# A change to a kernel

A Trainium2 kernel in Tile for eight cores. Each change is traced through the code before it is run; then its result is given, and at the end why.

## The inputs

From the reference program:

~~~python
D_MODEL = 1024
BATCH = 1
SEQ = 128
DEPTH = 1
DEC_BATCH = 1
DEC_SEQ = 1024
PAST_LEN = 128
GRID_W = 64
N_DIR = 2
N_DN_HEADS = 8
DN_HEAD_DIM = 128
D_DN = N_DN_HEADS * DN_HEAD_DIM
D_RG = 1024
N_RG_BLOCKS = 8
RG_BLOCK = D_RG // N_RG_BLOCKS
D_MIX = D_DN + D_RG
CONV_W = 4
CONV_PAD_L = 2
CONV_PAD_R = CONV_W - 1 - CONV_PAD_L
CHUNK = 64
RG_C = 8.0
EPS = 1e-6
OFF_Z = 3 * D_DN
OFF_B = 4 * D_DN
OFF_A = OFF_B + N_DIR * N_DN_HEADS
OFF_RX = OFF_A + N_DIR * N_DN_HEADS
OFF_RG = OFF_RX + D_RG
D_IN = OFF_RG + D_RG
kernel_name = 'hybrid_deltanet_rglru_diffusion_step'
_drawn_inputs = setup_float32
def setup_float32(seed: int = 0) -> dict:
    key = jax.random.key(0)
    ks = jax.random.split(key, 23)
    f32 = jnp.float32
    nrm = lambda k, shape, s: s * jax.random.normal(k, shape, f32)
    L = DEPTH
    dt = jnp.exp(jax.random.uniform(ks[14], (L, N_DIR, N_DN_HEADS), f32, math.log(1e-3), math.log(1e-1)))
    u = jax.random.uniform(ks[22], (L, N_DIR, D_RG), f32, 0.9, 0.999)
    log_sig = jnp.log(u) / RG_C
    return {
        'x_prompt': nrm(ks[0], (BATCH, SEQ, D_MODEL), 1.0),
        'x_sample': nrm(ks[1], (DEC_BATCH, DEC_SEQ, D_MODEL), 1.0),
        'state_delta': nrm(ks[2], (DEC_BATCH, L, N_DIR, N_DN_HEADS, DN_HEAD_DIM, DN_HEAD_DIM), 0.3),
        'state_rglru': nrm(ks[3], (DEC_BATCH, L, N_DIR, D_RG), 0.5),
        'c': nrm(ks[4], (DEC_BATCH, D_MODEL), 1.0),
        'c_ctx': nrm(ks[5], (D_MODEL,), 1.0),
        'ada_w': nrm(ks[6], (L, D_MODEL, 3 * D_MODEL), D_MODEL ** -0.5),
        'ada_b': nrm(ks[7], (L, 3 * D_MODEL), 0.02),
        'pre_norm_w': 1.0 + nrm(ks[8], (L, D_MODEL), 0.02),
        'post_norm_w': 1.0 + nrm(ks[9], (L, D_MODEL), 0.02),
        'w_in': nrm(ks[10], (L, D_MODEL, D_IN), D_MODEL ** -0.5),
        'w_out': nrm(ks[11], (L, D_MIX, D_MODEL), D_MIX ** -0.5),
        'dn_conv_w': nrm(ks[12], (L, CONV_W, 3 * D_DN), CONV_W ** -0.5),
        'dn_a_log': jnp.log(jax.random.uniform(ks[13], (L, N_DIR, N_DN_HEADS), f32, 1.0, 16.0)),
        'dn_dt_bias': dt + jnp.log(-jnp.expm1(-dt)),
        'dn_norm_w': 1.0 + nrm(ks[15], (L, DN_HEAD_DIM), 0.02),
        'rg_conv_w': nrm(ks[16], (L, CONV_W, D_RG), CONV_W ** -0.5),
        'rg_conv_b': nrm(ks[17], (L, D_RG), 0.01),
        'rg_w_r': nrm(ks[18], (L, N_DIR, N_RG_BLOCKS, RG_BLOCK, RG_BLOCK), RG_BLOCK ** -0.5),
        'rg_b_r': nrm(ks[19], (L, N_DIR, D_RG), 0.01),
        'rg_w_i': nrm(ks[20], (L, N_DIR, N_RG_BLOCKS, RG_BLOCK, RG_BLOCK), RG_BLOCK ** -0.5),
        'rg_b_i': nrm(ks[21], (L, N_DIR, D_RG), 0.01),
        'rg_lam': log_sig - jnp.log(-jnp.expm1(log_sig)),
    }
def setup_float32(seed=0):
    import zlib
    import numpy as np
    out = dict(_drawn_inputs(seed))
    spreads = {}
    factors = {'state_delta': 4.599,
     'state_rglru': 5.957,
     'post_norm_w': 15.892,
     'dn_norm_w': 27.297,
     'rg_conv_b': 3.656,
     'rg_b_r': 44.057,
     'rg_b_i': 8.0}
    for name, (base, spread) in spreads.items():
        noise = np.random.default_rng([zlib.crc32(name.encode()), seed]).standard_normal(out[name].shape)
        drawn = base * np.exp(spread * noise) if base else spread * noise
        out[name] = __import__('jax').numpy.asarray(drawn.astype(out[name].dtype))
    for name, factor in factors.items():
        out[name] = (out[name] * factor).astype(out[name].dtype)
    return out
def setup_inputs():
    return {k: jnp.asarray(v).astype(jnp.bfloat16) for k, v in setup_float32(0).items()}
~~~

## The kernel

This version passes the check below. Parts that the changes do not touch are left out, as marked.

~~~python
import math
import ml_dtypes
import numpy as np
import concourse.bass as bass
from concourse import mybir
BF = mybir.dt.bfloat16
F32 = mybir.dt.float32
AF = mybir.ActivationFunctionType
ALU = mybir.AluOpType
C8 = ("core_a", "core_b", "hbm")
GROUPS = [list(range(8))]
EPS = 1e-6
LEVELS = (2, 4, 8, 16, 32, 64)
def input_shard_spec():
    return {
        "x_sample": (None, C8, None),
        "x_prompt": (None, C8, None),
        "state_delta": (None, None, None, C8, None, None),
        "state_rglru": (None, None, None, C8),
        "ada_w": (None, None, C8),
        "ada_b": (None, C8),
        "dn_a_log": (None, None, C8),
# ... lines 23 to 30 left out
    }
def _consts():
    i = np.arange(128)
    p, f = i[:, None], i[None, :]
# ... lines 35 to 59 left out
    return np.concatenate(arrs, 1).astype(ml_dtypes.bfloat16), off
def _pos():
    quarter = 256
    freqs = np.exp(-math.log(10000.0) * np.arange(quarter, dtype=np.float32) / quarter)
    ar = np.arange(16, dtype=np.float32)[:, None] * freqs[None]
    ac = np.arange(64, dtype=np.float32)[:, None] * freqs[None]
    row = np.concatenate([np.sin(ar), np.cos(ar)], 1)
    col = np.concatenate([np.sin(ac), np.cos(ac)], 1)
    rows = np.repeat(row, 64, 0).reshape(8, 128, 512).transpose(1, 0, 2)
    cols = np.concatenate([col, col], 0)
    return (np.ascontiguousarray(rows).astype(ml_dtypes.bfloat16), cols.astype(ml_dtypes.bfloat16))
def kernel(tc, ins, outs):
    nc = tc.nc
    V, S, G, T = nc.vector, nc.scalar, nc.gpsimd, nc.tensor
# ... lines 74 to 79 left out
    NCC = cnp.shape[1]
    from contextlib import ExitStack
    st = ExitStack()
    sb = st.enter_context(tc.sbuf_pool(name="sb", bufs=1))
    pm = st.enter_context(tc.psum_pool(name="pm", bufs=4))
    po = st.enter_context(tc.psum_pool(name="po", bufs=4))
    pos = [0]
    def alloc(name, shape, dt, at=None):
        size = int(np.prod(shape[1:])) * mybir.dt.size(dt)
        size = (size + 31) // 32 * 32
        if at is None:
            at = pos[0]
            pos[0] += size
        return sb.tile(shape, dt, name=name, offset=at)
    def ps(dt=F32, n=512):
        return pm.tile([128, n], dt, name="m", tag="m")
    def ts(dt=F32, n=512):
        return po.tile([128, n], dt, name="o", tag="o")
    e1 = pos[0]
    XG = [alloc("xg%d" % h, [128, 8, 576], BF) for h in range(2)]
    ADA = alloc("ada", [128, 8, 384], BF)
    PER = alloc("per", [128, 512], BF)
    PEC = alloc("pec", [128, 512], BF)
    XS = [alloc("xs%d" % h, [128, 4, 144], BF) for h in range(2)]
    pos[0] = e1 + 32768
    WO = alloc("wo", [128, 16, 1024], BF, at=e1)
    e2 = pos[0]
    HT = alloc("ht", [128, 8, 1152], BF)
    W = alloc("w", [128, 6, 8, 128], BF)
    WBA = alloc("wba", [128, 8, 32], BF)
    UW = alloc("uw", [128, 9, 2, 2, 128], BF, at=e2)
    AQ = alloc("aq", [128, 8, 4, 128], BF, at=e2 + 9216)
    AA = [alloc("aa%d" % d, [128, 1152], F32, at=e2 + 18432 + 4608 * d) for d in (0, 1)]
    e3 = pos[0]
    RAW = alloc("raw", [128, 4, 1158], BF)
    SQ = alloc("sq", [128, 2, 1152], BF)
    TR = [alloc("tr%d" % d, [128, 1152], F32, at=e3 + 4640 * d) for d in (0, 1)]
    TI = [alloc("ti%d" % d, [128, 1152], BF, at=e3 + 9280 + 2304 * d) for d in (0, 1)]
    RECV1 = alloc("recv1", [128, 8, 160], BF, at=e3)
    RECV2 = alloc("recv2", [128, 8, 128], BF, at=e3 + 2560)
    ID = alloc("id", [128, 128], BF)
    CN = alloc("cn", [128, NCC], BF)
    C = {n: CN[:, o:o + w] for n, (o, w) in coff.items()}
    C["ident"] = ID[:]
    CF = alloc("cf", [128, 5, 128], F32)
    KQ = alloc("kq", [128, 2, 1152], BF)
    VT = alloc("vt", [128, 1152], BF)
    ZS = alloc("zs", [128, 1152], BF)
    GS = alloc("gs", [128, 1152], BF)
    XF = alloc("xf", [128, 1152], BF)
    PA = alloc("pa", [32, 128], BF)
    PB = alloc("pb", [32, 128], BF)
    PC = alloc("pc", [4, 3, 128], BF)
    AB = alloc("ab", [1, 4], BF)
    X = alloc("x", [128, 1024], BF)
    XP = alloc("xp", [16, 1024], BF)
    WRI = alloc("wri", [128, 2, 2, 128], BF)
    ST = alloc("st", [128, 2, 9, 128], BF)
    r8 = "(k p) -> k p"
    Y_ = nc.sync
    poolord = tc.manual_schedule(engines={mybir.EngineType.Pool, mybir.EngineType.Activation, mybir.EngineType.PE,
                                          mybir.EngineType.SP})
    poolord.__enter__()
    S.dma_start(out=PEC[:], in_=pc_dram[:, :])
    Y_.dma_start(out=X[:], in_=ins["x_sample"][0])
    S.dma_start(out=ID[:], in_=c_dram[:, 0:128])
    Y_.dma_start(out=PER[:], in_=pr_dram[:, bass.ds(pid, 1), :].rearrange("p o c -> p (o c)"))
    G.dma_start(out=PA[0:8, :], in_=ins["c_ctx"][:].rearrange(r8, p=128))
    S.dma_start(out=PA[8:16, :], in_=ins["c"][0].rearrange(r8, p=128))
    Y_.dma_start(out=XP[:], in_=ins["x_prompt"][0])
    G.dma_start(out=PA[16:19, :], in_=ins["ada_b"][0].rearrange(r8, p=128))
    G.dma_start(out=PA[19:27, :], in_=ins["pre_norm_w"][0].rearrange(r8, p=128))
    Y_.dma_start(out=ADA[:], in_=ins["ada_w"][0].rearrange("(k p) c -> p k c", p=128))
    win = ins["w_in"][0]
    def wload(g):
        base = (1024, 0, 2048, 4128, 3072, 5152)[g]
        Y_.dma_start(out=W[:, g, :, :],
                     in_=win[:, base:base + 1024][:, bass.ds(pid * 128, 128)].rearrange("(k p) c -> p k c", p=128))
    Y_.dma_start(out=CN[:], in_=c_dram[:, :])
    Y_.dma_start(out=WBA[:], in_=win[:, 4096:4128].rearrange("(k p) c -> p k c", p=128))
    def loads1():
        Y_.dma_start(out=PC[:], in_=ins["dn_conv_w"][0].rearrange("t (g c) -> t g c", g=3)[:, :, bass.ds(pid * 128, 128)])
        Y_.dma_start(out=AB[:, 0:2], in_=ins["dn_a_log"][0].rearrange("d o -> o d"))
        Y_.dma_start(out=AB[:, 2:4], in_=ins["dn_dt_bias"][0].rearrange("d o -> o d"))
        Y_.dma_start(out=PB[0:4, :], in_=ins["rg_conv_w"][0])
        Y_.dma_start(out=PB[4:5, :], in_=ins["rg_conv_b"][:, :])
        Y_.dma_start(out=PB[5:7, :], in_=ins["rg_b_r"][0])
        Y_.dma_start(out=PB[7:9, :], in_=ins["rg_b_i"][0])
        Y_.dma_start(out=PB[9:11, :], in_=ins["rg_lam"][0])
        Y_.dma_start(out=PB[11:13, :], in_=ins["state_rglru"][0, 0])
        Y_.dma_start(out=PB[13:14, :], in_=ins["dn_norm_w"][:, :])
        Y_.dma_start(out=PB[14:22, :], in_=ins["post_norm_w"][0].rearrange(r8, p=128))
    def loads2():
        for g in (0, 1, 3, 2, 4, 5):
            wload(g)
        Y_.dma_start(out=WRI[:, 0], in_=ins["rg_w_r"][0, :, 0].rearrange("d k j -> k d j"))
        Y_.dma_start(out=WRI[:, 1], in_=ins["rg_w_i"][0, :, 0].rearrange("d k j -> k d j"))
        Y_.dma_start(out=ST[:, 0, 0, :], in_=ins["state_delta"][0, 0, 0, 0])
        Y_.dma_start(out=ST[:, 1, 7, :], in_=ins["state_delta"][0, 0, 1, 0])
        for q in range(4):
            kk = (8, 12, 0, 4)[q]
            Y_.dma_start(out=WO[:, kk:kk + 4, :],
                         in_=ins["w_out"][0, kk * 128:(kk + 4) * 128, :].rearrange("(k p) c -> p k c", p=128))
    NH = alloc("nh", [128, 12], F32)
    PH = alloc("ph", [128, 12], F32)
    V.memset(NH[:], -0.5)
    V.memset(PH[:], 0.5)
    BCON = alloc("bcon", [128, 2], F32)
    V.memset(BCON[:], 128.0 * EPS * EPS)
    PAc = alloc("pac", [128, 32], F32)
    SC = alloc("sc", [128, 2, 8], BF)
    MY = alloc("my", [128, 6], F32)
    MOD = alloc("mod", [128, 8, 6], F32)
    SS = alloc("ss", [128, 2], F32)
    RSTD = alloc("rstd", [128, 2], F32)
    JUNK = alloc("junk", [128, 1024], BF)
    DG = alloc("dg", [128, 144], BF)
    GRP = ((0, 4), (4, 8), (8, 9))
    e4 = pos[0]
    PBUF = {}
    for g, (a, b_) in enumerate(GRP):
        for b in LEVELS:
            PBUF[g, b] = alloc("pl%d_%d" % (g, b), [128, 2, b_ - a, 128], BF)
    V.memset(SS[:], 1.0)
    S.activation(RSTD[:, 0:1], SS[:, 0:1], AF.Silu)
    for lo, hi in ((0, 2), (1026, 1029), (1157, 1158)):
        G.memset(RAW[:, :, lo:hi], 0.0)
    V.tensor_tensor(X[:, 0:512], X[:, 0:512], PER[:], ALU.add)
    V.tensor_tensor(X[:, 512:1024], X[:, 512:1024], PEC[:], ALU.add)
    S.activation(JUNK[:], X[:], AF.Square, accum_out=SS[:, 0:1])
    S.activation(JUNK[0:16, :], XP[:], AF.Square, accum_out=SS[0:16, 1:2])
    for c, m in ((0, 128), (1, 16)):
        G.tensor_scalar(RSTD[0:m, c:c + 1], SS[0:m, c:c + 1], 1.0 / 1024, EPS, ALU.mult, ALU.add)
        G.tensor_tensor(RSTD[0:m, c:c + 1], RSTD[0:m, c:c + 1], NH[0:m, 0:1], ALU.pow)
    tpa = ps(BF, 1024)
    T.transpose(tpa[:, 0:27], PA[0:27, :], C["ident"][0:27, 0:27])
    S.activation(SC[:].rearrange("p a b -> p (a b)"), tpa[:, 0:16], AF.Silu)
    V.tensor_scalar(DG[:, 0:128], C["ident"], RSTD[:, 0:1], None, ALU.mult)
    V.tensor_scalar(DG[0:16, 128:144], C["ident"][0:16, 0:16], RSTD[0:16, 1:2], None, ALU.mult)
    ccx = tc.collective(replica_groups=GROUPS, shared_outs=[XG[0][:], XG[1][:], MOD[:]], sems=3)
    cc = ccx.__enter__()
    xincs = []
    def xsend(h):
        for kk in (0, 2):
            p = ps()
# ... lines 225 to 261 left out
    MODv = MOD[:].rearrange("p s (j a) -> p (s j) a", a=2)
    SCL = alloc("scl", [128, 8, 2], F32)
# ... lines 264 to 278 left out
    CW = alloc("cw", [128, 16], F32)
# ... lines 280 to 282 left out
    ABC = alloc("abc", [128, 4], F32)
# ... lines 284 to 286 left out
    PBc = alloc("pbc", [128, 24], F32)
    V.tensor_copy(PBc[:, 0:22], tpb[:, 0:22])
    V.tensor_copy(CW[:, 12:16], PBc[:, 0:4])
    CWG = (1, 0, 2, 3)
    CD = alloc("cd", [128, 4, 4, 128], BF)
    for r in range(4):
        for t in range(4):
            (V if r < 2 else G).tensor_scalar(CD[:, r, t, :], C["ident"], CW[:, CWG[r] * 4 + t:CWG[r] * 4 + t + 1],
                                              None, ALU.mult)
    for b in LEVELS:
        for g in range(3):
            if g or b > 4:
                G.memset(PBUF[g, b][:], 0.0)
    CH = ((0, 512), (512, 512), (1024, 128))
    def roff(t0):
        return t0 + 2 if t0 < 1024 else t0 + 5
    def proj(g, evac):
        for t0, n in CH:
            p = ps()
            for k in range(8):
                T.matmul(p[:, 0:n], W[:, g, k, :], HT[:, k, t0:t0 + n], start=(k == 0), stop=(k == 7))
            evac(p, t0, n)
    def raw_evac(r):
        def f(p, t0, n):
            o = RAW[:, r, roff(t0):roff(t0) + n]
            if r < 2 and (t0 // 512) % 2 == 0:
                V.tensor_copy(o, p[:, 0:n])
            else:
                S.copy(o, p[:, 0:n])
        return f
    def conv(r, evac, later=None):
        for t0, n in CH:
            p = ps()
            for t in range(4):
                o = roff(t0) - 2 + t
                T.matmul(p[:, 0:n], CD[:, r, t, :], RAW[:, r, o:o + n], start=(t == 0), stop=(t == 3))
            if later is None:
                evac(p, t0, n)
            else:
                later.append((p, t0, n))
    def ba():
        p = ps()
        T.matmul(p[:, 0:288], C["zeros"], CN[:, 0:288], start=True, stop=False, skip_group_check=True)
        for i in range(9):
            for k in range(8):
                T.matmul(p[:, i * 32:(i + 1) * 32], HT[:, k, i * 128:(i + 1) * 128], WBA[:, k, :],
                         start=False, stop=(k == 7), skip_group_check=True)
        return p
    pba = ba()
    BA = alloc("ba", [128, 9, 4], F32)
    V.tensor_copy(BA[:], pba[:, 0:288].rearrange("p (i g h) -> p i g h", g=4, h=8)[:, :, :, bass.ds(pid, 1)]
                  .rearrange("p i g o -> p i (g o)"))
    BE = alloc("be", [128, 9, 2], F32)
    GG = alloc("gg", [128, 9, 2], F32)
    t1 = alloc("t1", [128, 9, 2], F32)
    t2 = alloc("t2", [128, 9, 2], F32)
    NEA = alloc("nea", [128, 2], F32)
# ... lines 344 to 347 left out
    V.scalar_tensor_tensor(t2[:], t1[:], -1.0, t1[:], ALU.mult, ALU.min)
    S.activation(t2[:], t2[:], AF.Exp)
    S.activation(NEA[:], ABC[:, 0:2], AF.Exp)
    SPL = alloc("spl", [128, 4], F32)
    V.scalar_tensor_tensor(SPL[:, 0:2], PBc[:, 9:11], -1.0, PBc[:, 9:11], ALU.mult, ALU.min)
    S.activation(SPL[:, 0:2], SPL[:, 0:2], AF.Exp)
    S.activation(t2[:], t2[:], AF.Ln, bias=1.0)
    S.activation(SPL[:, 0:2], SPL[:, 0:2], AF.Ln, bias=1.0)
    V.scalar_tensor_tensor(t1[:], t1[:], 0.0, t2[:], ALU.max, ALU.add)
    V.scalar_tensor_tensor(GG[:], t1[:], -1.0, NEA[:].unsqueeze(1).broadcast_to([128, 9, 2]), ALU.mult, ALU.mult)
    HC = alloc("hc", [128, 4], F32)
    V.tensor_scalar(SPL[:, 2:4], PBc[:, 9:11], -1.0, 0.0, ALU.mult, ALU.max)
    V.tensor_tensor(SPL[:, 0:2], SPL[:, 0:2], SPL[:, 2:4], ALU.add)
    V.tensor_scalar(HC[:, 0:2], SPL[:, 0:2], -4.0, None, ALU.mult)
    V.tensor_scalar(HC[:, 2:4], SPL[:, 0:2], 2.0, None, ALU.mult)
    proj(0, raw_evac(0))
    kconv = []
    conv(0, None, kconv)
    pg = ts()
    for j, (m, d) in enumerate(((0, 0), (1, 0), (4, 0), (2, 1), (3, 1), (4, 1))):
        T.matmul(pg[:, j * 9:(j + 1) * 9], CF[:, m, :], GG[:, :, d], start=True, stop=True)
    EX = alloc("ex", [128, 6, 9], F32)
    S.activation(EX[:].rearrange("p a b -> p (a b)"), pg[:, 0:54], AF.Exp)
    e5 = pos[0]
    RG_ = alloc("rmat", [128, 2, 9, 128], BF)
    for d, m in ((0, "LE"), (1, "GE")):
        V.tensor_tensor(RG_[:, d], C[m].unsqueeze(1).broadcast_to([128, 9, 128]),
                        GG[:, :, d].unsqueeze(2).broadcast_to([128, 9, 128]), ALU.mult)
    D = alloc("d", [128, 9, 4, 128], BF)
    NA = alloc("na", [128, 2, 2, 9, 128], BF)
    def decay(i):
        p = ts()
        for d, (m, ng) in enumerate((("GT", "NEGF"), ("LT", "NEGB"))):
            o = d * 256
            T.matmul(p[:, o:o + 128], C["ident"], C[ng], start=True, stop=False)
            T.matmul(p[:, o:o + 128], C[m], RG_[:, d, i, :], start=False, stop=True)
            T.matmul(p[:, o + 128:o + 256], C["ones"], RG_[:, d, i, :], start=True, stop=True)
        S.activation(D[:, i].rearrange("p a c -> p (a c)"), p[:], AF.Exp)
    for i in range(9):
        decay(i)
    def silu_sq(p, t0, n):
        S.activation(KQ[:, 0, t0:t0 + n], p[:, 0:n], AF.Silu)
        S.activation(SQ[:, 0, t0:t0 + n], KQ[:, 0, t0:t0 + n], AF.Square)
    for a in kconv:
        silu_sq(*a)
    pss = ps()
    for i in range(9):
        T.matmul(pss[:, i:i + 1], SQ[:, 0, i * 128:(i + 1) * 128], C["ones"][:, 0:1], start=True, stop=True)
    SK = alloc("sk", [128, 9], F32)
    RK2 = alloc("rk2", [128, 9], F32)
    IK = alloc("ik", [128, 9], F32)
    GAM = alloc("gam", [128, 2, 9], F32)
    KDS = alloc("kds", [128, 2, 9], F32)
    NEG = alloc("neg", [128, 2, 9], F32)
    V.tensor_scalar(SK[:], pss[:, 0:9], EPS, None, ALU.add)
    V.reciprocal(RK2[:], SK[:])
    V.tensor_tensor(GAM[:], BE[:].rearrange("p i d -> p d i"), RK2[:].unsqueeze(1).broadcast_to([128, 2, 9]), ALU.mult)
    G.tensor_tensor(IK[:], SK[:], PH[:, 0:9], ALU.pow)
    poolord.__exit__(None, None, None)
    def gram_k(i):
        pk = ts()
        sl = slice(i * 128, (i + 1) * 128)
        T.matmul(pk[:, 0:128], KQ[:, 0, sl], KQ[:, 0, sl], start=True, stop=True)
        for d in (0, 1):
            V.scalar_tensor_tensor(NA[:, d, 0, i, :], pk[:, 0:128], GAM[:, d, i:i + 1], D[:, i, 2 * d, :],
                                   ALU.mult, ALU.mult)
    def gram_q(a, b_):
        n = b_ - a
        for d in (0, 1):
            G.tensor_tensor(D[:, a:b_, 2 * d, :], D[:, a:b_, 2 * d, :],
                            GAM[:, d, a:b_].unsqueeze(2).broadcast_to([128, n, 128]), ALU.mult)
        pk = ps()
        for i in range(a, b_):
            sl = slice(i * 128, (i + 1) * 128)
            T.matmul(pk[:, (i - a) * 128:(i - a + 1) * 128], KQ[:, 0, sl], KQ[:, 1, sl], start=True, stop=True)
        for d in (0, 1):
            V.tensor_tensor(NA[:, d, 1, a:b_, :], pk[:, 0:n * 128].rearrange("p (i c) -> p i c", c=128),
                            D[:, a:b_, 2 * d, :], ALU.mult)
    e6 = pos[0]
    XX = alloc("xx", [128, 2, 9, 128], BF)
    YY = alloc("yy", [128, 2, 9, 128], BF)
    def half(tile, a, n, b, own, w=9):
        ap = tile[:]
        off = a * 128 + (0 if own else b)
        ds_ = w * 128 + (b if own else -b)
        return bass.AP(ap.tensor, ap.offset + off, [ap.ap[0], [ds_, 2], [2 * b, n * 64 // b], [1, b]])
    def half1(tile, d, i, b, own):
        e = d if own else 1 - d
        return tile[:, d, i, :].rearrange("p (q two b) -> p q two b", two=2, b=b)[:, :, e, :]
    def tri_init(g):
        a, b_ = GRP[g]
        n = b_ - a
        V.tensor_tensor(YY[:, :, a:b_], NA[:, :, 0, a:b_, :],
                        C["M1"].rearrange("p (d c) -> p d c", d=2).unsqueeze(2).broadcast_to([128, 2, n, 128]), ALU.mult)
        V.tensor_tensor(YY[:, :, a:b_], YY[:, :, a:b_],
                        C["ident"].unsqueeze(1).unsqueeze(1).broadcast_to([128, 2, n, 128]), ALU.add)
        p = ts(BF, 1024)
        for d in (0, 1):
            for i in range(n):
                u = d * n + i
                T.transpose(p[:, u * 128:(u + 1) * 128], YY[:, d, a + i, :], C["ident"])
        S.copy(XX[:, :, a:b_], p[:, 0:2 * n * 128].rearrange("p (d i c) -> p d i c", d=2, c=128))
    def tri_p(g, b):
        a, b_ = GRP[g]
        n = b_ - a
        PL = PBUF[g, b]
        pp = ts()
        for d in (0, 1):
            for i in range(n):
                o = (d * n + i) * 64
                T.matmul(pp[:, o:o + 64].rearrange("p (q b) -> p q b", b=b), NA[:, d, 0, a + i, :],
                         half1(XX, d, a + i, b, True), start=True, stop=True)
        m = C["ML%d" % b].rearrange("p (d c) -> p d c", d=2).unsqueeze(2).broadcast_to([128, 2, n, 64])
        for d in (0, 1):
            V.tensor_tensor(PL[:, d, :, :].rearrange("p n (q two b) -> p n q two b", two=2, b=b)[:, :, :, d, :],
                            pp[:, d * n * 64:(d + 1) * n * 64].rearrange("p (n q b) -> p n q b", n=n, b=b),
                            C["ML%d" % b][:, d * 64:(d + 1) * 64].rearrange("p (q b) -> p q b", b=b)
                            .unsqueeze(1).broadcast_to([128, n, 64 // b, b]), ALU.mult)
    def tri_u(g, b):
        a, b_ = GRP[g]
        n = b_ - a
        PL = PBUF[g, b]
        flat = lambda t: t[:, 0:2 * n * 64].rearrange("p (d q b) -> p d q b", d=2, b=b)
        py = ts()
        T.matmul(flat(py), C["ident"], half(YY, a, n, b, False), start=True, stop=False, skip_group_check=True)
        for d in (0, 1):
            for i in range(n):
                o = (d * n + i) * 64
                T.matmul(py[:, o:o + 64].rearrange("p (q b) -> p q b", b=b), PL[:, d, i, :],
                         half1(YY, d, a + i, b, False), start=False, stop=True, skip_group_check=True)
        if b < 64:
            px = ts()
            for d in (0, 1):
                for i in range(n):
                    o = (d * n + i) * 64
                    T.matmul(px[:, o:o + 64].rearrange("p (q b) -> p q b", b=b), YY[:, d, a + i, :],
                             half1(PL, d, i, b, True), start=True, stop=True)
            xo = half(XX, a, n, b, True)
            V.tensor_tensor(xo, flat(px), xo, ALU.add)
        S.copy(half(YY, a, n, b, False), flat(py))
    for i in range(8):
        gram_k(i)
        if i % 4 == 3:
            tri_init(i // 4)
    gram_k(8)
    tri_init(2)
    for b in LEVELS:
        for g in range(3):
            tri_p(g, b)
        for g in range(3):
            tri_u(g, b)
    G.tensor_tensor(KDS[:], GAM[:], EX[:, 1::3, :], ALU.mult)
    V.tensor_scalar(NEG[:], EX[:, 0::3, :], -1.0, None, ALU.mult)
    GP = alloc("gp", [128, 8, 2], F32)
    V.tensor_tensor(GP[:], MODv[:, 16:24, :], PBc[:, 14:22].unsqueeze(2).broadcast_to([128, 8, 2]), ALU.mult)
    GR = alloc("gr", [128, 2, 1024], BF)
    GDT = alloc("gdt", [128, 4, 128], BF)
    for w in (1, 0):
        for h in (0, 1):
            p = ps()
            for k in range(4):
                G.tensor_scalar(GDT[:, k, :], C["ident"], GP[:, h * 4 + k, w:w + 1], None, ALU.mult)
                T.matmul(p[:, k * 128:(k + 1) * 128], C["ones"], GDT[:, k, :], start=True, stop=True)
            S.copy(GR[:, w, h * 512:(h + 1) * 512], p[:])
    proj(1, raw_evac(1))
    conv(1, lambda p, t0, n: S.activation(KQ[:, 1, t0:t0 + n], p[:, 0:n], AF.Silu))
    for a, b_ in GRP:
        gram_q(a, b_)
    proj(3, raw_evac(3))
    conv(3, lambda p, t0, n: S.activation(XF[:, t0:t0 + n], p[:, 0:n], AF.Identity, bias=PBc[:, 4:5]))
    S.activation(SQ[:, 1, :], KQ[:, 1, :], AF.Square, scale=math.sqrt(128.0 * 128.0 * EPS))
    pqs = ps()
    for i in range(9):
        T.matmul(pqs[:, i:i + 1], SQ[:, 1, i * 128:(i + 1) * 128], C["ones"][:, 0:1], start=True, stop=True)
    QS = alloc("qs", [128, 9], F32)
    V.tensor_scalar(QS[:], pqs[:, 0:9], 1.0 / 128, 128.0 * EPS * EPS, ALU.mult, ALU.add)
    proj(2, raw_evac(2))
    conv(2, lambda p, t0, n: S.activation(VT[:, t0:t0 + n], p[:, 0:n], AF.Silu))
    KT = alloc("kt", [128, 9, 128], BF)
    TOK = alloc("tok", [128, 9, 3, 128], BF)
    KD = alloc("kd", [128, 9, 2, 128], BF)
    for a, b in ((0, 4), (4, 8), (8, 9)):
        n = b - a
        p = ps(BF, 1024)
        for i in range(a, b):
            T.transpose(p[:, (i - a) * 128:(i - a + 1) * 128], KQ[:, 0, i * 128:(i + 1) * 128], C["ident"])
        S.copy(KT[:, a:b, :].rearrange("p i c -> p (i c)"), p[:, 0:n * 128])
        pv = ps(BF, 1024)
        for i in range(a, b):
            T.transpose(pv[:, (i - a) * 128:(i - a + 1) * 128], VT[:, i * 128:(i + 1) * 128], C["ident"])
        V.tensor_tensor(TOK[:, a:b, 1, :], pv[:, 0:n * 128].rearrange("p (i c) -> p i c", c=128),
                        IK[:, a:b].unsqueeze(2).broadcast_to([128, n, 128]), ALU.mult)
    for d in (0, 1):
        G.tensor_tensor(TOK[:, 0:8, 2 * d, :], KT[:, 0:8, :], NEG[:, d, 0:8].unsqueeze(2).broadcast_to([128, 8, 128]), ALU.mult)
        G.tensor_tensor(KD[:, :, d, :], KT[:], KDS[:, d, :].unsqueeze(2).broadcast_to([128, 9, 128]), ALU.mult)
    HB = alloc("hb", [128, 4], F32)
    V.tensor_scalar(HB[:], PBc[:, 5:9], 0.5, None, ALU.mult)
    for d in (0, 1):
        for t0, n in CH:
            for w, dst in ((0, TR), (1, TI)):
                p = ps()
                T.matmul(p[:, 0:n], WRI[:, w, d, :], XF[:, t0:t0 + n], start=True, stop=True)
                S.activation(dst[d][:, t0:t0 + n], p[:, 0:n], AF.Tanh, scale=0.5, bias=HB[:, 2 * w + d:2 * w + d + 1])
    proj(4, lambda p, t0, n: S.activation(ZS[:, t0:t0 + n], p[:, 0:n], AF.Silu))
    proj(5, lambda p, t0, n: S.activation(GS[:, t0:t0 + n], p[:, 0:n], AF.Silu))
    for d in (0, 1):
        S.activation(AA[d][:], TR[d][:], AF.Exp, scale=HC[:, d:d + 1], bias=HC[:, d:d + 1])
        S.activation(TR[d][:], TR[d][:], AF.Tanh, scale=HC[:, 2 + d:3 + d], bias=HC[:, 2 + d:3 + d])
    RGS = alloc("rgs", [128, 2], BF)
    BX = [alloc("bx%d" % d, [128, 1152], BF, at=e5 + 2304 * d) for d in (0, 1)]
    HH = BX
    for d in (0, 1):
        G.tensor_scalar(TI[d][:], TI[d][:], 1.0, None, ALU.add)
        G.tensor_tensor(TI[d][:], TI[d][:], XF[:], ALU.mult)
        S.activation(BX[d][:], TR[d][:], AF.Sqrt, scale=0.25)
        V.tensor_tensor(TI[d][:], BX[d][:], TI[d][:], ALU.mult)
        V.scalar_tensor_tensor(BX[d][:], AA[d][:], 1.0, TI[d][:], ALU.add, ALU.mult)
        h0 = PBc[:, 11 + d:12 + d]
        if d == 0:
            V.tensor_tensor_scan(HH[d][:, 0:1024], AA[d][:, 0:1024], BX[d][:, 0:1024], h0, ALU.mult, ALU.add)
            V.tensor_tensor_scan(HH[d][:, 1024:1152], AA[d][:, 1024:1152], BX[d][:, 1024:1152], 0.0, ALU.mult, ALU.add)
            V.tensor_copy(RGS[:, 0:1], HH[0][:, 1151:1152])
        else:
            V.tensor_tensor_scan(HH[d][:, 1023::-1], AA[d][:, 1023::-1], BX[d][:, 1023::-1], h0, ALU.mult, ALU.add)
            V.tensor_tensor_scan(HH[d][:, 1151:1023:-1], AA[d][:, 1151:1023:-1], BX[d][:, 1151:1023:-1], 0.0, ALU.mult, ALU.add)
            V.tensor_copy(RGS[:, 1:2], HH[1][:, 1024:1025])
    SEND1 = alloc("send1", [128, 8, 160], BF)
    SEND2 = alloc("send2", [128, 8, 128], BF)
    V.tensor_tensor(HH[0][:], HH[0][:], HH[1][:], ALU.add)
    V.tensor_tensor(SEND1[:, :, 0:128], HH[0][:, 0:1024].rearrange("p (r c) -> p r c", c=128),
                    GS[:, 0:1024].rearrange("p (r c) -> p r c", c=128), ALU.mult)
    V.tensor_tensor(SEND1[:, :, 128:144], HH[0][:, 1024:1152].rearrange("p (r c) -> p r c", c=16),
                    GS[:, 1024:1152].rearrange("p (r c) -> p r c", c=16), ALU.mult)
    prg = ps(BF, 1024)
    T.transpose(prg[0:2, 0:128], RGS[:], C["ident"])
    RGT = alloc("rgt", [2, 128], BF)
    V.tensor_copy(RGT[:], prg[0:2, 0:128])
    QD = alloc("qd", [128, 4, 2, 128], BF)
    def post(i):
        p = ts()
        for d in (0, 1):
            if i < 8:
                T.matmul(p[:, d * 256:(d + 1) * 256], YY[:, d, i, :],
                         TOK[:, i, d:d + 2, :].rearrange("p a c -> p (a c)"), start=True, stop=True)
            else:
                o = d * 256 + (128 if d == 0 else 0)
                T.matmul(p[:, o:o + 128], YY[:, d, i, :], TOK[:, i, 1, :], start=True, stop=True)
        if i < 8:
            S.copy(UW[:, i].rearrange("p d a c -> p (d a c)"), p[:])
        else:
            for d in (0, 1):
                o = d * 256 + (128 if d == 0 else 0)
                S.copy(UW[:, i, d, 1 - d, :], p[:, o:o + 128])
            return
        pa = ts()
        qd = QD[:, i % 4]
        G.tensor_tensor(qd, KQ[:, 1, i * 128:(i + 1) * 128].unsqueeze(1).broadcast_to([128, 2, 128]),
                        D[:, i, 1::2, :], ALU.mult)
        T.matmul(pa[:], C["zeros"], CN[:, 0:512], start=True, stop=False, skip_group_check=True)
        T.matmul(pa[:, 256:512], C["ident"], qd.rearrange("p d c -> p (d c)"), start=False, stop=False, skip_group_check=True)
        for d in (0, 1):
            w = UW[:, i, d, d, :]
            T.matmul(pa[:, d * 128:(d + 1) * 128], w, KD[:, i, d, :], start=False, stop=True, skip_group_check=True)
            T.matmul(pa[:, 256 + d * 128:384 + d * 128], w, NA[:, d, 1, i, :], start=False, stop=True, skip_group_check=True)
        if i % 2:
            V.tensor_copy(AQ[:, i].rearrange("p a c -> p (a c)"), pa[:])
        else:
            S.copy(AQ[:, i].rearrange("p a c -> p (a c)"), pa[:])
    post(8)
    SDO = alloc("sdo", [128, 2, 128], BF)
    psd = ps()
    for d in (0, 1):
        T.matmul(psd[:, d * 128:(d + 1) * 128], KD[:, 8, d, :], UW[:, 8, d, 1 - d, :], start=True, stop=True)
    S.copy(SDO[:].rearrange("p d c -> p (d c)"), psd[:, 0:256])
    for i in (0, 7, 1, 6, 2, 5, 3, 4):
        post(i)
    for j in range(7):
        for d in (0, 1):
            i = j if d == 0 else 7 - j
            nx = i + 1 if d == 0 else i - 1
            p = ts()
            T.matmul(p[:, 0:128], KD[:, i, d, :], UW[:, i, d, 1 - d, :], start=True, stop=False)
            T.matmul(p[:, 0:128], AQ[:, i, d, :], ST[:, d, i, :], start=False, stop=True)
            V.scalar_tensor_tensor(ST[:, d, nx, :], ST[:, d, i, :], EX[:, 3 * d + 2, i:i + 1], p[:, 0:128],
                                   ALU.mult, ALU.add)
    def dn_out(a, b_):
        n = (b_ - a) * 128
        SO = alloc("so%d" % a, [128, n], BF, at=e6 + 256 * a)
        OT = alloc("ot%d" % a, [128, n], BF, at=e6 + 2304 + 256 * a)
        p = ts()
        T.matmul(p[:, 0:n], C["zeros"], CN[:, 0:n], start=True, stop=False, skip_group_check=True)
        for i in range(a, b_):
            o = p[:, (i - a) * 128:(i - a + 1) * 128]
            for d in (0, 1):
                T.matmul(o, UW[:, i, d, 1 - d, :], NA[:, d, 1, i, :], start=False, stop=False, skip_group_check=True)
        if a < 8:
            for i in range(a, b_):
                o = p[:, (i - a) * 128:(i - a + 1) * 128]
                for d in (0, 1):
                    T.matmul(o, ST[:, d, i, :], AQ[:, i, 2 + d, :], start=False, stop=False, skip_group_check=True)
        tok = slice(a * 128, b_ * 128)
        S.activation(SO[:, 0:n], p[:, 0:n], AF.Square)
        m = b_ - a
        p2 = ps()
        for i in range(m):
            T.matmul(p2[:, i:i + 1], SO[:, i * 128:(i + 1) * 128], C["ones"][:, 0:1], start=True, stop=True)
        F = alloc("f%d" % a, [128, 4], F32)
        V.scalar_tensor_tensor(F[:, 0:m], p2[:, 0:m], 1.0 / 128, QS[:, a:b_], ALU.mult, ALU.add)
        S.activation(F[:, 0:m], F[:, 0:m], AF.Sqrt)
        V.reciprocal(F[:, 0:m], F[:, 0:m])
        DF = alloc("df%d" % a, [128, n], BF, at=e6 + 4608 + 256 * a)
        for i in range(m):
            V.tensor_scalar(DF[:, i * 128:(i + 1) * 128], C["ident"], F[:, i:i + 1], None, ALU.mult)
        FA = ps()
        T.matmul(FA[:, 0:n], C["ones"], DF[:], start=True, stop=True)
        V.scalar_tensor_tensor(OT[:, 0:n], p[:, 0:n], PBc[:, 13:14], ZS[:, tok], ALU.mult, ALU.mult)
        c = 128 if a < 8 else 16
        dst = SEND2[:, a:b_, :] if a < 8 else SEND1[:, :, 144:160]
        V.tensor_tensor(dst, OT[:, 0:n].rearrange("p (r c) -> p r c", c=c),
                        FA[:, 0:n].rearrange("p (r c) -> p r c", c=c), ALU.mult)
    dn_out(8, 9)
    dn_out(0, 4)
    dn_out(4, 8)
    a2a = "R p S f -> S p R f"
    def exchange(recv, send):
        with tc.collective(replica_groups=GROUPS, shared_outs=[recv[:]], sems=1) as cc:
            (rs,) = cc.sems
            inc = cc.remote_dma_broadcast_einops(recv[:], send[:], remote_sem=rs, rearrange=a2a)
            cc.wait_inc(rs, inc, acquire=[recv[:]])
    FIN = alloc("fin", [128, 1024], BF)
    FP = alloc("fp", [16, 1024], BF)
    def out_norm(ys, m, gr, xres, dst):
        sx = alloc("sx%d" % m, [128, 4], F32)
        for h in range(2):
            S.activation(JUNK[0:m, h * 512:(h + 1) * 512], ys[h][0:m, :], AF.Square, accum_out=sx[0:m, h:h + 1])
        G.tensor_tensor(sx[0:m, 2:3], sx[0:m, 0:1], sx[0:m, 1:2], ALU.add)
        G.tensor_scalar(sx[0:m, 2:3], sx[0:m, 2:3], 1.0 / 1024, EPS, ALU.mult, ALU.add)
        G.tensor_tensor(sx[0:m, 2:3], sx[0:m, 2:3], NH[0:m, 0:1], ALU.pow)
        for h in range(2):
            hs = slice(h * 512, (h + 1) * 512)
            yb = alloc("yb%d%d" % (m, h), [128, 512], BF, at=e3 + 4608 + 1024 * (h + (2 if m == 128 else 0)))
            V.scalar_tensor_tensor(yb[0:m, :], ys[h][0:m, :], sx[0:m, 2:3], gr[0:m, hs], ALU.mult, ALU.mult)
            V.tensor_tensor(dst[0:m, hs], yb[0:m, :], xres[0:m, hs], ALU.add)
    exchange(RECV1, SEND1)
    exchange(RECV2, SEND2)
    ys = [ps() for _ in range(2)]
    for src in range(8):
        for h in range(2):
            T.matmul(ys[h][:], RECV1[:, src, 0:128], WO[:, 8 + src, h * 512:(h + 1) * 512],
                     start=(src == 0), stop=False)
    GFIN = alloc("gfin", [128, 8, 1024], BF, at=e2)
    GFP = alloc("gfp", [16, 8, 1024], BF, at=e4)
    GSD = alloc("gsd", [128, 8, 256], BF, at=e4 + 16384)
    GRG = alloc("grg", [2, 8, 128], BF)
    for src in range(8):
        for h in range(2):
            T.matmul(ys[h][:], RECV2[:, src, :], WO[:, src, h * 512:(h + 1) * 512], start=False, stop=(src == 7))
    out_norm(ys, 128, GR[:, 1, :], X, FIN)
    yp = [ps() for _ in range(2)]
    for src in range(8):
        for t in (1, 0):
# ... lines 709 to 717 left out
    S.dma_start(out=outs[1][0].rearrange("(r p) c -> p r c", r=8), in_=GFIN[:])
    with tc.collective(replica_groups=GROUPS, shared_outs=[GSD[:], GFP[:], GRG[:]], sems=3) as cc:
        s0, s1, s2 = cc.sems
        i2 = cc.remote_dma_broadcast_einops(GRG[:], RGT[:], remote_sem=s2, repeat="R p f -> S p R f")
        i0 = cc.remote_dma_broadcast_einops(GSD[:], SDO[:].rearrange("p d c -> p (d c)"), remote_sem=s0, repeat="R p f -> S p R f")
        i1 = cc.remote_dma_broadcast_einops(GFP[:], FP[:], remote_sem=s1, repeat="R p f -> S p R f")
        cc.wait_inc(s2, i2, acquire=[GRG[:]])
        cc.wait_inc(s0, i0, acquire=[GSD[:]])
        cc.wait_inc(s1, i1, acquire=[GFP[:]])
    nc.sync.dma_start(out=outs[3][0, 0].rearrange("d (r p) -> d r p", r=8), in_=GRG[:])
    nc.sync.dma_start(out=outs[0][0].rearrange("(r p) c -> p r c", r=8), in_=GFP[:])
    for d in (0, 1):
        nc.sync.dma_start(out=outs[2][0, 0, d].rearrange("h k v -> k h v"), in_=GSD[:, :, d * 128:(d + 1) * 128])
    print("SBUF per partition", pos[0])
    st.close()
~~~

## The check

Each version is built for the chip and then run in the instruction-level simulator with its race detector on. The run must end, and the outputs must be finite and agree with the reference within bounds. A version can fail by a data race, a semaphore race, a deadlock, NaN or inf, wrong values, a read of memory that it has not written, or a refusal by the build. The simulator fills memory that was never written with NaN and refuses most reads of bytes that still belong to an earlier tile. Tile gives a tile its slot at its first write; tiles of one tag take their slots in the order in which the code first writes them, while other ready work may be reordered; a deadlock over slots is found when the kernel is built.

## Change 1, to the kernel above

~~~diff
--- before.py
+++ after.py
@@ -300,8 +300,8 @@
     CH = ((0, 512), (512, 512), (1024, 128))
     def roff(t0):
         return t0 + 2 if t0 < 1024 else t0 + 5
-    def proj(g, evac):
-        for t0, n in CH:
+    def proj(g, evac, ch=CH):
+        for t0, n in ch:
             p = ps()
             for k in range(8):
                 T.matmul(p[:, 0:n], W[:, g, k, :], HT[:, k, t0:t0 + n], start=(k == 0), stop=(k == 7))
@@ -309,7 +309,7 @@
     def raw_evac(r):
         def f(p, t0, n):
             o = RAW[:, r, roff(t0):roff(t0) + n]
-            if r < 2 and (t0 // 512) % 2 == 0:
+            if r < 2 or (t0 // 512) % 2 == 0:
                 V.tensor_copy(o, p[:, 0:n])
             else:
                 S.copy(o, p[:, 0:n])
@@ -361,8 +361,11 @@
     V.tensor_scalar(HC[:, 0:2], SPL[:, 0:2], -4.0, None, ALU.mult)
     V.tensor_scalar(HC[:, 2:4], SPL[:, 0:2], 2.0, None, ALU.mult)
     proj(0, raw_evac(0))
-    kconv = []
-    conv(0, None, kconv)
+    proj(1, raw_evac(1), CH[0:1])
+    def silu_sq(p, t0, n):
+        S.activation(KQ[:, 0, t0:t0 + n], p[:, 0:n], AF.Silu)
+        S.activation(SQ[:, 0, t0:t0 + n], KQ[:, 0, t0:t0 + n], AF.Square)
+    conv(0, silu_sq)
     pg = ts()
     for j, (m, d) in enumerate(((0, 0), (1, 0), (4, 0), (2, 1), (3, 1), (4, 1))):
         T.matmul(pg[:, j * 9:(j + 1) * 9], CF[:, m, :], GG[:, :, d], start=True, stop=True)
@@ -383,34 +386,21 @@
             T.matmul(p[:, o:o + 128], C[m], RG_[:, d, i, :], start=False, stop=True)
             T.matmul(p[:, o + 128:o + 256], C["ones"], RG_[:, d, i, :], start=True, stop=True)
         S.activation(D[:, i].rearrange("p a c -> p (a c)"), p[:], AF.Exp)
-    for i in range(9):
-        decay(i)
-    def silu_sq(p, t0, n):
-        S.activation(KQ[:, 0, t0:t0 + n], p[:, 0:n], AF.Silu)
-        S.activation(SQ[:, 0, t0:t0 + n], KQ[:, 0, t0:t0 + n], AF.Square)
-    for a in kconv:
-        silu_sq(*a)
-    pss = ps()
-    for i in range(9):
-        T.matmul(pss[:, i:i + 1], SQ[:, 0, i * 128:(i + 1) * 128], C["ones"][:, 0:1], start=True, stop=True)
     SK = alloc("sk", [128, 9], F32)
     RK2 = alloc("rk2", [128, 9], F32)
     IK = alloc("ik", [128, 9], F32)
     GAM = alloc("gam", [128, 2, 9], F32)
     KDS = alloc("kds", [128, 2, 9], F32)
     NEG = alloc("neg", [128, 2, 9], F32)
-    V.tensor_scalar(SK[:], pss[:, 0:9], EPS, None, ALU.add)
-    V.reciprocal(RK2[:], SK[:])
-    V.tensor_tensor(GAM[:], BE[:].rearrange("p i d -> p d i"), RK2[:].unsqueeze(1).broadcast_to([128, 2, 9]), ALU.mult)
-    G.tensor_tensor(IK[:], SK[:], PH[:, 0:9], ALU.pow)
-    poolord.__exit__(None, None, None)
-    def gram_k(i):
-        pk = ts()
-        sl = slice(i * 128, (i + 1) * 128)
-        T.matmul(pk[:, 0:128], KQ[:, 0, sl], KQ[:, 0, sl], start=True, stop=True)
-        for d in (0, 1):
-            V.scalar_tensor_tensor(NA[:, d, 0, i, :], pk[:, 0:128], GAM[:, d, i:i + 1], D[:, i, 2 * d, :],
-                                   ALU.mult, ALU.mult)
+    def gram_k(a, b_):
+        pk = ps()
+        for i in range(a, b_):
+            sl = slice(i * 128, (i + 1) * 128)
+            T.matmul(pk[:, (i - a) * 128:(i - a + 1) * 128], KQ[:, 0, sl], KQ[:, 0, sl], start=True, stop=True)
+        for i in range(a, b_):
+            for d in (0, 1):
+                V.scalar_tensor_tensor(NA[:, d, 0, i, :], pk[:, (i - a) * 128:(i - a + 1) * 128], GAM[:, d, i:i + 1],
+                                       D[:, i, 2 * d, :], ALU.mult, ALU.mult)
     def gram_q(a, b_):
         n = b_ - a
         for d in (0, 1):
@@ -485,12 +475,25 @@
             xo = half(XX, a, n, b, True)
             V.tensor_tensor(xo, flat(px), xo, ALU.add)
         S.copy(half(YY, a, n, b, False), flat(py))
-    for i in range(8):
-        gram_k(i)
-        if i % 4 == 3:
-            tri_init(i // 4)
-    gram_k(8)
+    for i in range(4):
+        decay(i)
+    pss = ps()
+    for i in range(9):
+        T.matmul(pss[:, i:i + 1], SQ[:, 0, i * 128:(i + 1) * 128], C["ones"][:, 0:1], start=True, stop=True)
+    V.tensor_scalar(SK[:], pss[:, 0:9], EPS, None, ALU.add)
+    V.reciprocal(RK2[:], SK[:])
+    V.tensor_tensor(GAM[:], BE[:].rearrange("p i d -> p d i"), RK2[:].unsqueeze(1).broadcast_to([128, 2, 9]), ALU.mult)
+    G.tensor_tensor(IK[:], SK[:], PH[:, 0:9], ALU.pow)
+    gram_k(0, 4)
+    for i in range(4, 8):
+        decay(i)
+    tri_init(0)
+    gram_k(4, 8)
+    decay(8)
+    tri_init(1)
+    gram_k(8, 9)
     tri_init(2)
+    poolord.__exit__(None, None, None)
     for b in LEVELS:
         for g in range(3):
             tri_p(g, b)
@@ -498,23 +501,10 @@
             tri_u(g, b)
     G.tensor_tensor(KDS[:], GAM[:], EX[:, 1::3, :], ALU.mult)
     V.tensor_scalar(NEG[:], EX[:, 0::3, :], -1.0, None, ALU.mult)
-    GP = alloc("gp", [128, 8, 2], F32)
-    V.tensor_tensor(GP[:], MODv[:, 16:24, :], PBc[:, 14:22].unsqueeze(2).broadcast_to([128, 8, 2]), ALU.mult)
-    GR = alloc("gr", [128, 2, 1024], BF)
-    GDT = alloc("gdt", [128, 4, 128], BF)
-    for w in (1, 0):
-        for h in (0, 1):
-            p = ps()
-            for k in range(4):
-                G.tensor_scalar(GDT[:, k, :], C["ident"], GP[:, h * 4 + k, w:w + 1], None, ALU.mult)
-                T.matmul(p[:, k * 128:(k + 1) * 128], C["ones"], GDT[:, k, :], start=True, stop=True)
-            S.copy(GR[:, w, h * 512:(h + 1) * 512], p[:])
-    proj(1, raw_evac(1))
+    proj(1, raw_evac(1), CH[1:])
     conv(1, lambda p, t0, n: S.activation(KQ[:, 1, t0:t0 + n], p[:, 0:n], AF.Silu))
     for a, b_ in GRP:
         gram_q(a, b_)
-    proj(3, raw_evac(3))
-    conv(3, lambda p, t0, n: S.activation(XF[:, t0:t0 + n], p[:, 0:n], AF.Identity, bias=PBc[:, 4:5]))
     S.activation(SQ[:, 1, :], KQ[:, 1, :], AF.Square, scale=math.sqrt(128.0 * 128.0 * EPS))
     pqs = ps()
     for i in range(9):
@@ -540,6 +530,56 @@
     for d in (0, 1):
         G.tensor_tensor(TOK[:, 0:8, 2 * d, :], KT[:, 0:8, :], NEG[:, d, 0:8].unsqueeze(2).broadcast_to([128, 8, 128]), ALU.mult)
         G.tensor_tensor(KD[:, :, d, :], KT[:], KDS[:, d, :].unsqueeze(2).broadcast_to([128, 9, 128]), ALU.mult)
+    QD = alloc("qd", [128, 4, 2, 128], BF)
+    def post(i):
+        p = ts()
+        for d in (0, 1):
+            if i < 8:
+                T.matmul(p[:, d * 256:(d + 1) * 256], YY[:, d, i, :],
+                         TOK[:, i, d:d + 2, :].rearrange("p a c -> p (a c)"), start=True, stop=True)
+            else:
+                o = d * 256 + (128 if d == 0 else 0)
+                T.matmul(p[:, o:o + 128], YY[:, d, i, :], TOK[:, i, 1, :], start=True, stop=True)
+        if i < 8:
+            S.copy(UW[:, i].rearrange("p d a c -> p (d a c)"), p[:])
+        else:
+            for d in (0, 1):
+                o = d * 256 + (128 if d == 0 else 0)
+                S.copy(UW[:, i, d, 1 - d, :], p[:, o:o + 128])
+            return
+        pa = ts()
+        qd = QD[:, i % 4]
+        G.tensor_tensor(qd, KQ[:, 1, i * 128:(i + 1) * 128].unsqueeze(1).broadcast_to([128, 2, 128]),
+                        D[:, i, 1::2, :], ALU.mult)
+        T.matmul(pa[:], C["zeros"], CN[:, 0:512], start=True, stop=False, skip_group_check=True)
+        T.matmul(pa[:, 256:512], C["ident"], qd.rearrange("p d c -> p (d c)"), start=False, stop=False, skip_group_check=True)
+        for d in (0, 1):
+            w = UW[:, i, d, d, :]
+            T.matmul(pa[:, d * 128:(d + 1) * 128], w, KD[:, i, d, :], start=False, stop=True, skip_group_check=True)
+            T.matmul(pa[:, 256 + d * 128:384 + d * 128], w, NA[:, d, 1, i, :], start=False, stop=True, skip_group_check=True)
+        if i % 2:
+            V.tensor_copy(AQ[:, i].rearrange("p a c -> p (a c)"), pa[:])
+        else:
+            S.copy(AQ[:, i].rearrange("p a c -> p (a c)"), pa[:])
+    post(8)
+    SDO = alloc("sdo", [128, 2, 128], BF)
+    psd = ps()
+    for d in (0, 1):
+        T.matmul(psd[:, d * 128:(d + 1) * 128], KD[:, 8, d, :], UW[:, 8, d, 1 - d, :], start=True, stop=True)
+    S.copy(SDO[:].rearrange("p d c -> p (d c)"), psd[:, 0:256])
+    for i in (0, 7, 1, 6, 2, 5, 3, 4):
+        post(i)
+    for j in range(7):
+        for d in (0, 1):
+            i = j if d == 0 else 7 - j
+            nx = i + 1 if d == 0 else i - 1
+            p = ts()
+            T.matmul(p[:, 0:128], KD[:, i, d, :], UW[:, i, d, 1 - d, :], start=True, stop=False)
+            T.matmul(p[:, 0:128], AQ[:, i, d, :], ST[:, d, i, :], start=False, stop=True)
+            V.scalar_tensor_tensor(ST[:, d, nx, :], ST[:, d, i, :], EX[:, 3 * d + 2, i:i + 1], p[:, 0:128],
+                                   ALU.mult, ALU.add)
+    proj(3, raw_evac(3))
+    conv(3, lambda p, t0, n: S.activation(XF[:, t0:t0 + n], p[:, 0:n], AF.Identity, bias=PBc[:, 4:5]))
     HB = alloc("hb", [128, 4], F32)
     V.tensor_scalar(HB[:], PBc[:, 5:9], 0.5, None, ALU.mult)
     for d in (0, 1):
@@ -557,8 +597,7 @@
     BX = [alloc("bx%d" % d, [128, 1152], BF, at=e5 + 2304 * d) for d in (0, 1)]
     HH = BX
     for d in (0, 1):
-        G.tensor_scalar(TI[d][:], TI[d][:], 1.0, None, ALU.add)
-        G.tensor_tensor(TI[d][:], TI[d][:], XF[:], ALU.mult)
+        V.scalar_tensor_tensor(TI[d][:], TI[d][:], 1.0, XF[:], ALU.add, ALU.mult)
         S.activation(BX[d][:], TR[d][:], AF.Sqrt, scale=0.25)
         V.tensor_tensor(TI[d][:], BX[d][:], TI[d][:], ALU.mult)
         V.scalar_tensor_tensor(BX[d][:], AA[d][:], 1.0, TI[d][:], ALU.add, ALU.mult)
@@ -582,54 +621,6 @@
     T.transpose(prg[0:2, 0:128], RGS[:], C["ident"])
     RGT = alloc("rgt", [2, 128], BF)
     V.tensor_copy(RGT[:], prg[0:2, 0:128])
-    QD = alloc("qd", [128, 4, 2, 128], BF)
-    def post(i):
-        p = ts()
-        for d in (0, 1):
-            if i < 8:
-                T.matmul(p[:, d * 256:(d + 1) * 256], YY[:, d, i, :],
-                         TOK[:, i, d:d + 2, :].rearrange("p a c -> p (a c)"), start=True, stop=True)
-            else:
-                o = d * 256 + (128 if d == 0 else 0)
-                T.matmul(p[:, o:o + 128], YY[:, d, i, :], TOK[:, i, 1, :], start=True, stop=True)
-        if i < 8:
-            S.copy(UW[:, i].rearrange("p d a c -> p (d a c)"), p[:])
-        else:
-            for d in (0, 1):
-                o = d * 256 + (128 if d == 0 else 0)
-                S.copy(UW[:, i, d, 1 - d, :], p[:, o:o + 128])
-            return
-        pa = ts()
-        qd = QD[:, i % 4]
-        G.tensor_tensor(qd, KQ[:, 1, i * 128:(i + 1) * 128].unsqueeze(1).broadcast_to([128, 2, 128]),
-                        D[:, i, 1::2, :], ALU.mult)
-        T.matmul(pa[:], C["zeros"], CN[:, 0:512], start=True, stop=False, skip_group_check=True)
-        T.matmul(pa[:, 256:512], C["ident"], qd.rearrange("p d c -> p (d c)"), start=False, stop=False, skip_group_check=True)
-        for d in (0, 1):
-            w = UW[:, i, d, d, :]
-            T.matmul(pa[:, d * 128:(d + 1) * 128], w, KD[:, i, d, :], start=False, stop=True, skip_group_check=True)
-            T.matmul(pa[:, 256 + d * 128:384 + d * 128], w, NA[:, d, 1, i, :], start=False, stop=True, skip_group_check=True)
-        if i % 2:
-            V.tensor_copy(AQ[:, i].rearrange("p a c -> p (a c)"), pa[:])
-        else:
-            S.copy(AQ[:, i].rearrange("p a c -> p (a c)"), pa[:])
-    post(8)
-    SDO = alloc("sdo", [128, 2, 128], BF)
-    psd = ps()
-    for d in (0, 1):
-        T.matmul(psd[:, d * 128:(d + 1) * 128], KD[:, 8, d, :], UW[:, 8, d, 1 - d, :], start=True, stop=True)
-    S.copy(SDO[:].rearrange("p d c -> p (d c)"), psd[:, 0:256])
-    for i in (0, 7, 1, 6, 2, 5, 3, 4):
-        post(i)
-    for j in range(7):
-        for d in (0, 1):
-            i = j if d == 0 else 7 - j
-            nx = i + 1 if d == 0 else i - 1
-            p = ts()
-            T.matmul(p[:, 0:128], KD[:, i, d, :], UW[:, i, d, 1 - d, :], start=True, stop=False)
-            T.matmul(p[:, 0:128], AQ[:, i, d, :], ST[:, d, i, :], start=False, stop=True)
-            V.scalar_tensor_tensor(ST[:, d, nx, :], ST[:, d, i, :], EX[:, 3 * d + 2, i:i + 1], p[:, 0:128],
-                                   ALU.mult, ALU.add)
     def dn_out(a, b_):
         n = (b_ - a) * 128
         SO = alloc("so%d" % a, [128, n], BF, at=e6 + 256 * a)
@@ -668,6 +659,17 @@
     dn_out(8, 9)
     dn_out(0, 4)
     dn_out(4, 8)
+    GP = alloc("gp", [128, 8, 2], F32)
+    V.tensor_tensor(GP[:], MODv[:, 16:24, :], PBc[:, 14:22].unsqueeze(2).broadcast_to([128, 8, 2]), ALU.mult)
+    GR = alloc("gr", [128, 2, 1024], BF)
+    GDT = alloc("gdt", [128, 8, 128], BF)
+    for w in (1, 0):
+        for h in (0, 1):
+            p = ps()
+            for k in range(4):
+                G.tensor_scalar(GDT[:, h * 4 + k, :], C["ident"], GP[:, h * 4 + k, w:w + 1], None, ALU.mult)
+                T.matmul(p[:, k * 128:(k + 1) * 128], C["ones"], GDT[:, h * 4 + k, :], start=True, stop=True)
+            S.copy(GR[:, w, h * 512:(h + 1) * 512], p[:])
     a2a = "R p S f -> S p R f"
     def exchange(recv, send):
         with tc.collective(replica_groups=GROUPS, shared_outs=[recv[:]], sems=1) as cc:
@@ -690,6 +692,8 @@
             V.tensor_tensor(dst[0:m, hs], yb[0:m, :], xres[0:m, hs], ALU.add)
     exchange(RECV1, SEND1)
     exchange(RECV2, SEND2)
+    tailord = tc.manual_schedule(engines={mybir.EngineType.PE})
+    tailord.__enter__()
     ys = [ps() for _ in range(2)]
     for src in range(8):
         for h in range(2):
@@ -728,5 +732,6 @@
     nc.sync.dma_start(out=outs[0][0].rearrange("(r p) c -> p r c", r=8), in_=GFP[:])
     for d in (0, 1):
         nc.sync.dma_start(out=outs[2][0, 0, d].rearrange("h k v -> k h v"), in_=GSD[:, :, d * 128:(d + 1) * 128])
+    tailord.__exit__(None, None, None)
     print("SBUF per partition", pos[0])
     st.close()
~~~

### Trace

1. Hunks in diff order.
 - `proj` gains `ch=CH`. It touches the same W, HT and tag "m".
 - `raw_evac`: `and` becomes `or`. This picks the evacuating engine for RAW.
 - `proj(1, ..., CH[0:1])` moves early, and conv(0) evacuates directly through `silu_sq` into KQ[:,0] and SQ[:,0].
 - `gram_k` becomes grouped, with `pk = ps()` (tag "m") instead of `ts()`.
 - decay, pss, gram_k and tri_init are interleaved, and `poolord.__exit__` moves after `tri_init(2)`.
 - The GP/GR/GDT block moves after dn_out, and GDT grows from 4 to 8 blocks.
 - proj(3) and conv(3) move down. QD, post, SDO/psd and the ST chain move up, ahead of proj(3), proj(4) and proj(5).
 - The TI add and multiply fuse into one `V.scalar_tensor_tensor`.
 - `tailord` orders PE manually through the tail.

2. `raw_evac`: for r<2 all three chunks go to V. For r=2,3, t0=0 and t0=1024 go to V and t0=512 goes to S. Either engine may read PSUM and write bf16 to SBUF. `roff` is unchanged, so the columns are 2:514, 514:1026 and 1029:1157, and the pads 0:2, 1026:1029 and 1157:1158 stay with the earlier memset. Harmless.

3. Split proj(1): chunk (0,512) is written early and `CH[1:]` later, both before `conv(1)`. The weights come from `wload(1)`, second in `for g in (0, 1, 3, 2, 4, 5)`. Each chunk is written once, and RAW row 1 has no other user between.

4. Can tags jam inside the extended manual section? PE takes "m" for proj(0) three times, proj(1) once and conv(0) three times, then pss, gram_k(0,4), gram_k(4,8) and gram_k(8,9). V or S drains each, in the same order as PE fills them. On "o" the order is pg, decay 0..3, decay 4..7, tri_init(0), decay 8, tri_init(1), tri_init(2).
 ACT drains those in the same sequence: EX, D[0..3], D[4..7], XX group 0, D[8], XX group 1, XX group 2. gram_k(0,4) needs D[:,0..3] and GAM, and both are produced by earlier entries. No entry waits on one placed after it.

5. Grouped `pk`: i-a runs 0..3, so columns 0:512 of F32, one 2 KiB bank. The four matmuls cover disjoint columns, each with `start=True, stop=True`. A later start clears bits over the bank, not data, as the Trainium skill's PSUM page states, and none of the four accumulates further. The sums stand.

6. The sums of squares: pss reads SQ[:, 0], written by `silu_sq` for all three chunks before decay(0) on ACT. GAM comes before gram_k(0,4), and KDS/NEG still follow. In tri_init(0), NA[:, :, 0, 0:4] is complete after gram_k(0,4). Sound.

7. The moved post block: which bytes does it write? `UW = alloc("uw", [128, 9, 2, 2, 128], BF, at=e2)` takes 9*2*2*128*2 = 9216 bytes, e2..e2+9216. `AQ` is at e2+9216 with 8192 bytes, ending at e2+17408. `HT = alloc("ht", [128, 8, 1152], BF)` lies at e2 with 18432 bytes. UW and AQ therefore lie wholly on HT.

8. Is HT dead when post first writes UW? `proj` reads `HT[:, k, t0:t0 + n]`. Before the change every proj, 0 to 5, stood ahead of post(8). After it, `proj(3, raw_evac(3))`, `proj(4, ...)` and `proj(5, ...)` stand after the whole post and ST block. HT is not dead there.
 UW gets its bytes at its first write, `S.copy(UW[:, i, d, 1 - d, :], p[:, o:o + 128])` of post(8). That needs HT released, and the release depends on every accessor of HT, including the 3*8 matmuls of each of proj(3), proj(4) and proj(5).

9. Could the scheduler simply pull proj(3..5) ahead of that copy? PE and ACT are free of manual order there, since `poolord.__exit__` stands after tri_init(2), and proj(3) has no data dependence on post. The question is therefore whether proj(3) can get its PSUM tile.
 proj takes `p = ps()`, tag "m". In code order, before proj(3)'s first "m" tile, stands `psd = ps()`, also tag "m". Tiles of one tag are first written in code order, so psd must be written first.
 psd's first write is `T.matmul(psd[:, d * 128:(d + 1) * 128], KD[:, 8, d, :], UW[:, 8, d, 1 - d, :], ...)`, and it reads UW.

10. The chain closes: psd's matmul waits for UW[:,8]. The UW copy waits for HT's release. HT's release waits for the matmuls of proj(3), proj(4) and proj(5). Their "m" tiles wait behind psd's first write. Free slots do not help, because the order within tag "m" blocks, not the count of four.
 On tag "o" the same stall appears: post(8).p, post(0).p, post(0).pa and post(7).p can fill the four slots with the draining copies blocked on UW or behind it. No printed line releases HT earlier.

11. Correction to a possible reading of step 8: silent overwriting of HT, giving wrong values, would need UW to take the bytes while HT still has accessors. Tile tracks releases, so a wait is the expected effect. A refused read would be the outcome only if an overlapping offset were granted early.

12. AA at e2+18432 overlaps W, 9216 bytes, so through W's groups 0..3 and half of group 4. AA is first written by the Exp after proj(5) in code, so W is dead there. TR and TI over RAW and SQ: conv(3) precedes the Tanh writes, and SQ[:,1] was read by pqs earlier. Both clear.

13. dn_out's SO, OT and DF lie on XX and YY from e6. The last YY readers are the posts, which precede. BX on rmat: decay is finished. No new conflict here.

14. TI fusion: (TI+1)*XF, bf16 operands in SBUF, all on partitions starting at 0, in place element by element. It equals the two removed G instructions up to rounding of the intermediate.

15. GP/GR/GDT: written before `out_norm` reads GR. PBc and MODv are ready long before. GDT grows by 1024 bytes; the full SBUF total cannot be formed from the printed lines.

16. `tailord`: PE order in the tail is code order. ys uses two "m" tiles, and yp two more. Part of the yp block is left out, so no claim is made about it. It comes after the chain of step 10 in any case.

17. Weighing: the only certain fault is the cycle UW–HT–tag "m" of step 10, present on every schedule because it is made of release and first-write-order rules. It should show when the build allocates slots, before any simulation. The alternative of step 11 would be a stale or overwritten HT. The forecast is a deadlock found by the build.

Verdict before the run: it deadlocks (chance of passing: 4 in 100).

### Result

The version deadlocked.

~~~text
concourse.bass_interp.DeadlockException: Deadlock detected!
Tile uw_121 (needed by I-1312, InstTensorCopy from kernel.py::548) is waiting for a slot of tag 'offset=32768 bytes=9216 bufs=1 align_bytes=32' of pool 'sb' (bufs=1); live tiles on the bytes of that tag's free slots: ht_118.
Tile o_1336 (needed by I-1338, InstMatmult from kernel.py::554) is waiting for a slot of tag 'o' (without tag= or offset=, a tile's tag is its name) of pool 'po' (bufs=4); all of that tag's slots are held by o_1309, o_1319, o_1323, o_1332.
If the tiles on a line above must be live at the same time, raise bufs= for their tag or give some of them another tag.
If tiles on the same bytes must be live at the same time, give one of them other bytes, for example with offset= or a larger ring window.
Core 0, ins I-1313, InstTensorCopy from kernel.py::548 deadlocked waiting for instruction I-1312, InstTensorCopy from kernel.py::548 to start in instruction I-1313
Core 0, ins I-1316, InstMatmult from kernel.py::568 deadlocked waiting for instruction I-1312, InstTensorCopy from kernel.py::548 to complete in instruction I-1316
Core 0, ins I-1317, InstMatmult from kernel.py::568 deadlocked waiting for instruction I-1313, InstTensorCopy from kernel.py::548 to complete in instruction I-1317
Core 0, ins I-1317, InstMatmult from kernel.py::568 deadlocked waiting for instruction I-1316, InstMatmult from kernel.py::568 to start in instruction I-1317
Core 0, ins I-1318, InstTensorCopy from kernel.py::569 deadlocked waiting for instruction I-1317, InstMatmult from kernel.py::568 to complete in instruction I-1318
Core 0, ins I-1318, InstTensorCopy from kernel.py::569 deadlocked waiting for instruction I-1316, InstMatmult from kernel.py::568 to complete in instruction I-1318
Core 0, ins I-1327, InstMatmult from kernel.py::558 deadlocked waiting for instruction I-1322, InstTensorCopy from kernel.py::544 to complete in instruction I-1327
[cut]
~~~

## Trying a fix

Steps 7 to 10 found this: uw_121, 9216 bytes at offset 32768, waits for ht_118; the four held "o" slots queue behind it. UW and AQ need bytes dead before post(8), without growing the pool: the PBUF levels from e4 (27648 bytes) hold both, 17408 bytes.

~~~diff
--- before.py
+++ after.py
@@ -108,6 +108,4 @@
     W = alloc("w", [128, 6, 8, 128], BF)
     WBA = alloc("wba", [128, 8, 32], BF)
-    UW = alloc("uw", [128, 9, 2, 2, 128], BF, at=e2)
-    AQ = alloc("aq", [128, 8, 4, 128], BF, at=e2 + 9216)
     AA = [alloc("aa%d" % d, [128, 1152], F32, at=e2 + 18432 + 4608 * d) for d in (0, 1)]
     e3 = pos[0]
@@ -197,4 +195,6 @@
     GRP = ((0, 4), (4, 8), (8, 9))
     e4 = pos[0]
+    UW = alloc("uw", [128, 9, 2, 2, 128], BF, at=e4)
+    AQ = alloc("aq", [128, 8, 4, 128], BF, at=e4 + 9216)
     PBUF = {}
     for g, (a, b_) in enumerate(GRP):
~~~

The last PBUF reads are in tri_u, which post already needs through YY, so UW and AQ wait for nothing placed after them. GFP and GSD, also from e4, are first written after dn_out has read UW and AQ. The total stays as in the failing version, including the 1024 bytes added to GDT. Remaining risks are that total, the unprinted yp lines under tailord, and a fault hidden behind the first. Chance of passing: 84 in 100.

The patched version passed the check.

The pass confirms that the bytes from `e4` serve `UW` and `AQ`, and that the SBUF total and the unprinted yp lines under `tailord` are no fault; the patched version was not run on a chip. The patch cures the fault, and the change stays whole. The try's "which post already needs through YY" is too broad: `post(8)` reads only chunk 8 of `YY`, while `UW` lies on `PBUF` levels of group 0 and `AQ` on levels of groups 0 and 1. What `UW` and `AQ` wait for is the last use of those levels, and every such use stands before `post(8)` in code, so no cycle can form. Moving proj(3) to proj(5) ahead of `post(8)` should also serve, though it was not run, but it takes back part of the reordering.

## Why change 1 failed

The rule is the stated one: Tile keeps the first writes of overlapping offset tiles in program order, each waiting for the last use of the tiles written earlier on its bytes, and tiles of one tag are first written in code order. Before the change, every proj stood before `post(8)`, so the last use of `HT` preceded the first write of `UW` in code and no tag could hold it back.

On a chip. The build stops while the instructions are being ordered, so no program exists and nothing reaches a chip.

The trace in hindsight. The forecast was right. Steps 7 to 10 decided it, and the pass with only `UW` and `AQ` moved bears them out. Step 10's "post(8).p, post(0).p, post(0).pa and post(7).p" fits the four holders of tag "o". The message settles step 11's doubt: UW waits and does not overwrite HT. The printed lines show psd's matmul I-1316 waiting for the `UW` copy I-1312, but name no tile that waits for tag "m", so the link from psd to proj(3) rests on the order rule. Step 16 made no claim about the left-out yp lines. The patched version showed no second fault.

To carry over. When a block moves ahead of others, check each tile it first writes at a fixed offset against the tile already on those bytes: if a reader of the older tile now comes later in code, look for anything that holds that reader behind the moved block, be it a shared pool tag, an engine's manual order or a data dependence.
